# A change to a kernel

A Trainium2 kernel in raw Bass. Each change is traced through the code before it is run; then its result is given, and at the end why.

## The inputs

From the reference program:

~~~python
D_MODEL = 1024
BATCH = 1
SEQ = 512
DEPTH = 2
D_MIX = 1024
M_HEADS = 4
M_HEAD_DIM = 96
M_WIDTH = M_HEADS * M_HEAD_DIM
M_CHUNK = 128
CONV_WIDTH = 4
A_HEADS = 6
A_NOPE = 64
A_ROPE = 32
A_QK_DIM = A_NOPE + A_ROPE
A_V_DIM = 64
A_WIDTH = A_HEADS * A_V_DIM
A_Q_RANK = 256
A_KV_RANK = 128
ROPE_THETA = 10000.0
Q_BLOCK = 128
C_GROUPS = 4
C_GROUP_DIM = 64
C_WIDTH = C_GROUPS * C_GROUP_DIM
C_CHUNK = 128
IN_SIZES = (M_WIDTH, M_WIDTH, M_WIDTH, M_WIDTH, M_HEADS, M_HEADS,
            A_Q_RANK, A_KV_RANK, A_ROPE, C_WIDTH, C_WIDTH)
D_IN = 4 * M_WIDTH + 2 * M_HEADS + A_Q_RANK + A_KV_RANK + A_ROPE + 2 * C_WIDTH
N_GROUPS = 4
EXPERTS_PER_GROUP = 8
N_EXPERTS = N_GROUPS * EXPERTS_PER_GROUP
TOP_K = 2
D_EXPERT = 256
MOE_BLOCK = 256
EPS = 1e-6
N_MEM = 256
HEAD_DIM = 64
ROT_DIM = HEAD_DIM // 4
ROPE_THETA_2 = 500000.0
NEG_INF = -1e30
N_MIXERS = 3
A_HEADS_2 = D_MODEL // HEAD_DIM
A_WIDTH_2 = A_HEADS_2 * HEAD_DIM
A_PATTERNS = ((128, 1), (512, 4), (2048, 16))
def setup_inputs(seed=0):
    out = dict(first_inputs(seed))
    for name, value in second_inputs(seed + 1).items():
        if name != "x":
            out[name + "_2"] = value
    return out
def setup_inputs(seed=0):
    import zlib
    import numpy as np
    out = dict(_drawn_inputs(seed))
    spreads = {}
    factors = {'m_conv_b': 3.65,
     'a_q_norm': 4.406,
     'a_kv_norm': 2.764,
     'a_q_head_norm': 5.742,
     'a_k_head_norm': 4.276,
     'c_v_norm': 8.0,
     'c_b_s': 2.912,
     'ffn_norm': 3.095,
     'b_group': 8.0,
     'b_expert': 5.574,
     'b_lam_q1_2': 64.0,
     'b_lam_k1_2': 64.0,
     'b_lam_q2_2': 200.0,
     'b_lam_k2_2': 8.0,
     'mem_pre_g_2': 3.049,
     'ffn_post_g_2': 3.163,
     'b_sub_g_2': 19.262}
    for name, (base, spread) in spreads.items():
        noise = np.random.default_rng([zlib.crc32(name.encode()), seed]).standard_normal(out[name].shape)
        drawn = base * np.exp(spread * noise) if base else spread * noise
        out[name] = jnp.asarray(drawn.astype(out[name].dtype))
    for name, factor in factors.items():
        out[name] = (out[name] * factor).astype(out[name].dtype)
    return out
~~~

## The kernel

This version passes the check below. Parts that the changes do not touch are left out, as marked.

~~~python
import concourse.bass as bass
from concourse import mybir
from contextlib import ExitStack
P = 128
D = 1024
S = 512
TT = S // P
KC = D // P
LAYERS = 2
BANK = 512
EPS = 1e-6
M_HEADS, M_DIM = 4, 96
# ... lines 13 to 60 left out
def program(nc, a):
# ... lines 62 to 66 left out
    with ctx:
# ... lines 68 to 85 left out
        ps = ctx.enter_context(nc.psum_tensor("ps", [P, 8, BANK], f32))
# ... lines 87 to 151 left out
        def take(engine, what, n=1):
# ... lines 153 to 1600 left out
        UNITS = KC * TT
        def dilated_pe(pe):
# ... lines 1603 to 1633 left out
            def output(n):
                c, t = divmod(n, TT)
                pe.wait_ge(l_probT_act, n + 1)
                pe.wait_ge(l_probT_dve, n + 1)
                if t == 0 and c:
                    pe.wait_ge(l_out_read, c)
                for s in range(TT):
                    for j in range(2):
                        at = 2 * D + c * P + j * HD
                        m = T.matmul(ps[j * HD:(j + 1) * HD, 6, t * P:(t + 1) * P], qkv[:, s, at:at + HD],
                                     l_probT[n % 4][:, j, s, :], start=s == 0, stop=s == TT - 1)
                m.then_inc(l_out, 1)
            turn_q(0)
            turn_k(0)
            for i in range(UNITS + 3):
                if i < UNITS:
                    scores(i)
                if 0 <= i - 2 < UNITS:
# ... lines 1652 to 1656 left out
                if 0 <= i - 3 < UNITS:
                    output(i - 3)
        def dilated_dve(dve):
# ... lines 1660 to 1683 left out
            for i in range(UNITS + 2):
                if i < UNITS:
                    masked(i)
                if 0 <= i - 1 < UNITS:
# ... lines 1688 to 1690 left out
                if 0 <= i - 2 < UNITS:
                    copy_probs(i - 2)
        def dilated_act(act):
# ... lines 1694 to 1709 left out
            def finish(c):
                act.wait_ge(l_out, (c + 1) * TT)
                A.activation(featv[:, c, :], ps[:, 6, :], ACT.Copy).then_inc(l_out_read, 1)
            queries(0)
            for i in range(UNITS + 3):
                if i < UNITS:
# ... lines 1716 to 1718 left out
                if 0 <= i - 2 < UNITS:
                    copy_probs(i - 2)
                if i >= 6 and i % TT == 2:
                    finish(i // TT - 1)
        def dilated_pool(pool):
            for n in range(UNITS):
                pool.wait_ge(l_inverted, n + 1)
                for j in range(2):
                    op = G.tensor_scalar(l_prob[n % 4][:, j, :], l_prob[n % 4][:, j, :], l_rinv[:, n % 4, j:j + 1], 1.0,
                                         ALU.mult, ALU.mult)
                op.then_inc(l_scaled, 1)
        def dilated(name, eng, l):
            if name == "pe":
                reads_settled(name, eng)
                eng.wait_ge(rotated, l + 1)
                mix_settled(name, eng, l)
                dilated_pe(eng)
            if name == "dve":
                eng.wait_ge(par2_loaded[1], 32)
                dilated_dve(eng)
            if name == "act":
                dilated_act(eng)
            if name == "pool":
                dilated_pool(eng)
        neg_lam = stat[:, 200:201]
        d_qT, d_kT = [view(tmp, i * 1024, S) for i in range(2)], [view(tmp, i * 1024 + 512, S) for i in range(2)]
        d_prob = [view(tmp, 2048 + i * 1024, 2, S) for i in range(4)]
        d_diff = [view(tmp, 6144 + i * 512, S) for i in range(2)]
        d_probT = [view(tmp, 7168 + i * 512, TT, P) for i in range(3)]
        d_junk = [view(tmp, 8704 + i * P, P) for i in range(6)]
        d_nmax, d_rsum, d_rinv = view(stat, 0, 4, 2), view(stat, 8, 4, 2), view(stat, 16, 4, 2)
        d_plain, d_small = view(stat, 32, 2, TT), view(stat, 40, 2, TT)
        d_roots, d_large, d_fits, d_factor = (view(stat, 48 + 16 * i, 2, 2, TT) for i in range(4))
        Q0, U0 = KC, UNITS
        def differential_pe(pe, l):
            def turn_q(c):
                if c:
                    pe.wait_ge(l_kT_ready, Q0 + c)
                if c >= 5:
                    pe.wait_ge(d_outT, c - 4)
                for t in range(TT):
                    m = T.transpose(ps[:, 7, t * P:(t + 1) * P], qkv[:, t, c * P:(c + 1) * P], ident)
                m.then_inc(l_q_turned, 1)
            def turn_k(c):
                pe.wait_ge(l_qT_ready, Q0 + c + 1)
                for t in range(TT):
                    m = T.transpose(ps[:, 7, t * P:(t + 1) * P], qkv[:, t, D + c * P:D + (c + 1) * P], ident)
                m.then_inc(l_k_turned, 1)
            def turn_out(c):
                pe.wait_ge(d_out_scaled, c + 1)
                pe.wait_ge(l_kT_ready, Q0 + min(c + 5, KC))
                if c:
                    pe.wait_ge(d_outT, c)
                for t in range(TT):
                    m = T.transpose(ps[:, 7, t * P:(t + 1) * P], qkv[:, t, c * P:(c + 1) * P], ident)
                m.then_inc(d_out_turned, 1)
            def scores(n):
                c, t = divmod(n, TT)
                if t == 0:
                    pe.wait_ge(l_kT_ready, Q0 + c + 1)
                if n >= 2:
                    pe.wait_ge(l_probs, U0 + n - 1)
                for j in range(2):
                    h = slice(j * HD, (j + 1) * HD)
                    m = T.matmul(ps[:, (n % 2) * 2 + j, :], d_qT[c % 2][h, t * P:(t + 1) * P], d_kT[c % 2][h, :],
                                 start=True, stop=True)
                m.then_inc(l_scores, 1)
            def turn_diff(n):
                pe.wait_ge(d_mixed, n + 1)
                if n:
                    pe.wait_ge(d_probT_ready, n)
                for s in range(TT):
                    m = T.transpose(ps[:, 4, s * P:(s + 1) * P], d_diff[n % 2][:, s * P:(s + 1) * P], ident)
                m.then_inc(d_turned, 1)
            def output(n):
                c, t = divmod(n, TT)
                pe.wait_ge(d_probT_ready, n + 1)
                if n >= 2:
                    pe.wait_ge(d_read, n - 1)
                for s in range(TT):
                    m = T.matmul(ps[:, 5 + n % 2, 0:P], d_probT[n % 3][:, s, :], qkv[:, s, 2 * D + c * P:2 * D + (c + 1) * P],
                                 start=s == 0, stop=s == TT - 1)
# ... lines 1801 to 1816 stand in the diff
                if i >= UNITS:
# ... lines 1818 to 1824 stand in the diff
                pe.wait_ge(d_outT, c + 1)
                if c < KC - 1:
                    for t in range(TT):
                        out_products(pe, t, (c,))
        def differential_dve(dve, l):
            def keys(c):
                dve.wait_ge(l_k_turned, Q0 + c + 1)
                if c >= 2:
                    dve.wait_ge(l_scores, U0 + (c - 1) * TT)
                V.tensor_copy(d_kT[c % 2], ps[:, 7, :]).then_inc(l_kT_ready, 1)
            def maximum(n):
                dve.wait_ge(l_scores, U0 + n + 1)
                if n >= 4:
                    dve.wait_ge(l_probs, U0 + n - 3)
                V.tensor_reduce(d_nmax[:, n % 4, :], ps[:, (n % 2) * 2:(n % 2) * 2 + 2, :], AX.X, ALU.max,
                                negate=True).then_inc(d_max, 1)
            def invert(n):
                dve.wait_ge(l_probs, U0 + n + 1)
                if n >= 4:
                    dve.wait_ge(d_weighed, n - 3)
                V.reciprocal(d_rinv[:, n % 4, :], d_rsum[:, n % 4, :]).then_inc(l_inverted, 1)
            def mixed(n):
                dve.wait_ge(d_weighed, n + 1)
                if n >= 2:
                    dve.wait_ge(d_turned, n - 1)
                V.scalar_tensor_tensor(out=d_diff[n % 2], in0=d_prob[n % 4][:, 0, :], scalar=d_rinv[:, n % 4, 0:1],
                                       in1=d_prob[n % 4][:, 1, :], op0=ALU.mult, op1=ALU.add).then_inc(d_mixed, 1)
            def finish(n):
                c, t = divmod(n, TT)
                dve.wait_ge(l_out, U0 + n + 1)
                V.tensor_copy(qkv[:, t, c * P:(c + 1) * P], ps[:, 5 + n % 2, 0:P]).then_inc(d_read, 1)
            def square_sum(n):
                c, t = divmod(n, TT)
                o = qkv[:, t, c * P:(c + 1) * P]
                dve.wait_ge(d_read, n + 1)
                V.tensor_scalar(d_junk[n % 2], o, 1e15, -1e15, ALU.min, ALU.max)
                dve.drain()
                V.tensor_tensor_reduce(out=d_junk[4 + n % 2], in0=d_junk[n % 2], in1=d_junk[n % 2], scale=1.0, scalar=0.0, op0=ALU.mult, op1=ALU.add,
                                       accum_out=d_plain[:, c % 2, t:t + 1])
            def chunk_sums(c):
                k = c % 2
                if c >= 2:
                    dve.wait_ge(d_out_scaled, c - 1)
                dve.drain()
                V.tensor_scalar(d_roots[:, k, 0, :], d_plain[:, k, :], 1.0 / P, None, ALU.mult)
                dve.wait_ge(d_squared, (c + 1) * TT)
                V.tensor_scalar(d_large[:, k, 0, :], d_small[:, k, :], 2.0 ** -60, None, ALU.is_ge)
                V.tensor_scalar(d_fits[:, k, 0, :], d_small[:, k, :], 2.0 ** -4, 2.0 ** -66, ALU.is_lt, ALU.mult)
# ... lines 1873 to 1879 stand in the diff
                    keys(i // TT + 1)
                if 0 <= i - 1 < UNITS:
# ... lines 1882 to 1893 stand in the diff
                if c >= 2:
                    act.wait_ge(l_scores, U0 + (c - 1) * TT)
                A.activation(d_qT[c % 2], ps[:, 7, :], ACT.Copy, scale=float(HD) ** -0.5).then_inc(l_qT_ready, 1)
            def expo(n):
                act.wait_ge(d_max, n + 1)
                if n >= 4:
                    act.wait_ge(d_mixed, n - 3)
                for j in range(2):
                    op = A.activation(d_prob[n % 4][:, j, :], ps[:, (n % 2) * 2 + j, :], ACT.Exp, bias=d_nmax[:, n % 4, j:j + 1],
                                      accum_out=d_rsum[:, n % 4, j:j + 1])
                op.then_inc(l_probs, 1)
            def copy_diff(n):
                act.wait_ge(d_turned, n + 1)
                if n >= 3:
                    act.wait_ge(l_out, U0 + n - 2)
                A.activation(d_probT[n % 3], ps[:, 4, :].rearrange("p (s q) -> p s q", s=TT), ACT.Copy).then_inc(d_probT_ready, 1)
            def square(n):
                c, t = divmod(n, TT)
                act.wait_ge(d_read, n + 1)
                if t == 0 and c >= 2:
                    act.wait_ge(d_sums, c - 1)
                if n >= 2:
                    act.wait_ge(d_squared, n - 1)
                A.activation(d_junk[2 + n % 2], qkv[:, t, c * P:(c + 1) * P], ACT.Square, scale=2.0 ** -66,
                             accum_out=d_small[:, c % 2, t:t + 1]).then_inc(d_squared, 1)
            def copy_out(c):
# ... lines 1920 to 1934 stand in the diff
                copy_out(c)
        def differential_pool(pool):
            def weigh(n):
                pool.wait_ge(l_inverted, U0 + n + 1)
                G.tensor_tensor(out=d_rinv[:, n % 4, 1:2], in0=neg_lam, in1=d_rinv[:, n % 4, 1:2], op=ALU.mult)
                pool.drain()
                G.tensor_scalar(d_prob[n % 4][:, 1, :], d_prob[n % 4][:, 1, :], d_rinv[:, n % 4, 1:2], 1.0,
                                ALU.mult, ALU.mult).then_inc(d_weighed, 1)
            def roots(c):
                k = c % 2
                plain = d_roots[:, k, 0, :]
                pool.wait_ge(d_sums, c + 1)
                G.tensor_scalar(plain, plain, EPS, None, ALU.add)
                pool.drain()
                both = d_roots[:, k].rearrange("p a t -> p (a t)")
                G.tensor_tensor(out=both, in0=both, in1=bcast(stat[:, 255:256], [P, 2 * TT]), op=ALU.pow)
            def choose_root(c):
                k = c % 2
                plain, far, factor = d_roots[:, k, 0, :], d_roots[:, k, 1, :], d_factor[:, k, 0, :]
                pool.drain()
                G.tensor_tensor(out=far, in0=far, in1=d_fits[:, k, 0, :], op=ALU.mult)
                pool.drain()
                G.tensor_tensor(out=far, in0=far, in1=plain, op=ALU.subtract)
                pool.drain()
                G.tensor_tensor(out=far, in0=far, in1=d_large[:, k, 0, :], op=ALU.mult)
                pool.drain()
                G.tensor_tensor(out=factor, in0=plain, in1=far, op=ALU.add)
            def scale_out(c):
                k = c % 2
                pool.drain()
                for t in range(TT):
                    o = qkv[:, t, c * P:(c + 1) * P]
                    m = G.tensor_scalar(o, o, d_factor[:, k, 0, t:t + 1], 1.0 - LAM_INIT, ALU.mult, ALU.mult)
                m.then_inc(d_out_scaled, 1)
            pool.wait_ge(lam_ready, 1)
# ... lines 1970 to 1981 stand in the diff
                scale_out(c)
        def difference_weight(name, eng):
            lam = p2(1, "lam").rearrange("p (a w) -> p a w", a=4)
            pair = stat[:, 201:203]
            if name == "dve":
                V.tensor_tensor(lam[:, 0, :], lam[:, 0, :], lam[:, 1, :], ALU.mult)
                V.tensor_tensor(lam[:, 2, :], lam[:, 2, :], lam[:, 3, :], ALU.mult)
                eng.drain()
                V.tensor_reduce(stat[:, 201:202], lam[:, 0, :], AX.X, ALU.add)
                V.tensor_reduce(stat[:, 202:203], lam[:, 2, :], AX.X, ALU.add).then_inc(lam_sums, 1)
            if name == "act":
                eng.wait_ge(lam_sums, 1)
                A.activation(pair, pair, ACT.Exp).then_inc(lam_exps, 1)
            if name == "dve":
                eng.wait_ge(lam_exps, 1)
                V.tensor_tensor(neg_lam, stat[:, 202:203], stat[:, 201:202], ALU.subtract)
                eng.drain()
                V.tensor_scalar(neg_lam, neg_lam, -LAM_INIT, None, ALU.add).then_inc(lam_ready, 1)
        def differential(name, eng, l):
            if name == "pe":
                reads_settled(name, eng)
                eng.wait_ge(rotated, l + 1)
                mix_settled(name, eng, l)
                differential_pe(eng, l)
            if name == "dve":
                differential_dve(eng, l)
            if name == "act":
                differential_act(eng, l)
            if name == "pool":
                differential_pool(eng)
        LO, HI = slice(0, S // 2), slice(S // 2, S)
        LOW_K, HIGH_K = slice(0, KC // 2), slice(KC // 2, KC)
        quarters = [view(wk, i * 256, 256) for i in range(8)] + [view(rows, i * 256, 256) for i in range(4)]
        feat_diff = [view(big, i * 1024, KC // 2, 256) for i in range(4)]
        w_sum = [[view(big, 4096 * (1 + b) + i * 1024, KC // 2, 256) for i in range(4)] for b in range(2)]
        mix_feat_sum = [view(tmp, i * 1024, KC // 2, 256) for i in range(4)]
        mix_w_diff = [view(tmp, 4096 + i * 1024, KC // 2, 256) for i in range(4)]
        mix_staged = [view(tmp, 8192 + i * 256, 256) for i in range(8)]
        STAGES = ("mix", "query", "gate", "down")
        FAST = {"mix": 10, "query": 2, "gate": FC - 2, "down": 4}
        UP_FULL, SILU = {k: 7 for k in STAGES}, {"mix": 3, "query": 3, "gate": 5, "down": 5}
        HIDDEN, ADDED = {"mix": 4, "query": 4, "gate": 6, "down": 4}, {k: 3 for k in STAGES}
        SUMS = {"mix": 6, "query": 2, "gate": FC // 2, "down": DOWN_SLOTS}
        def stage_base(per, halves, l, stage):
            each = [per[k] * FAST[k] // halves for k in STAGES]
            return l * sum(each) + sum(each[:STAGES.index(stage)])
        def g_full(stage, l, n, i):
            return LAYERS * PAIRS + stage_base(UP_FULL, 2, l, stage) + 7 * (n // 2) + 4 * (n % 2) + i + 1
        def g_act(stage, l, n, i):
            return LAYERS * PAIRS + stage_base(SILU, 1, l, stage) + SILU[stage] * n + i + 1
        def g_dve(stage, l, n, i):
            return LAYERS * PAIRS + stage_base(HIDDEN, 1, l, stage) + HIDDEN[stage] * n + i + 1
        def g_pool(stage, l, n, i):
            return stage_base(ADDED, 1, l, stage) + 3 * n + i + 1
        def g_sums(stage, l, b):
            return l * sum(SUMS.values()) + sum(SUMS[k] for k in STAGES[:STAGES.index(stage)]) + b + 1
        def form_differences(dve, b11, b12, b21, b22, into):
            t1, t2, t3, t4 = into
            V.tensor_tensor(t1, b12, b11, ALU.subtract)
            V.tensor_tensor(t3, b22, b12, ALU.subtract)
            dve.drain()
            V.tensor_tensor(t2, b22, t1, ALU.subtract)
            dve.drain()
            return V.tensor_tensor(t4, b21, t2, ALU.subtract)
        def form_sums(dve, a11, a12, a21, a22, into):
            s1, s2, s3, s4 = into
            V.tensor_tensor(s1, a21, a22, ALU.add)
            V.tensor_tensor(s3, a11, a21, ALU.subtract)
            dve.drain()
            V.tensor_tensor(s2, s1, a11, ALU.subtract)
            dve.drain()
            return V.tensor_tensor(s4, a12, s2, ALU.subtract)
        def differences(dve, w, into):
            lo, hi = w[:, LOW_K, :], w[:, HIGH_K, :]
            form_differences(dve, lo[:, :, LO], lo[:, :, HI], hi[:, :, LO], hi[:, :, HI], into).then_inc(blocks_summed, 1)
        def sums(dve, w, into):
            lo, hi = w[:, LOW_K, :], w[:, HIGH_K, :]
            form_sums(dve, lo[:, :, LO], hi[:, :, LO], lo[:, :, HI], hi[:, :, HI], into).then_inc(blocks_summed, 1)
        def weight_sums(dve, n, w, b):
            dve.wait_ge(w_loaded[n % 2], 16 * (n // 2 + 1))
# ... lines 2062 to 2242 left out
        def out_products(pe, t, ks):
            for k in ks:
                assert k == begun["next"][t]
                m = T.matmul(begun["banks"][t], featv[:, k, t * P:(t + 1) * P], begun["w"][:, k, :], start=k == 0, stop=k == KC - 1)
                begun["next"][t] = k + 1
            return m
        def out_projection(name, eng, l, post, nxt, attended=False):
# ... lines 2250 to 2256 left out
            for half in range(2):
# ... lines 2258 to 2263 left out
                for t in range(TT):
                    if name == "pe" and going:
                        out_products(eng, t, range(begun["next"][t], KC)).then_inc(bank_full, 1)
# ... lines 2267 to 2392 left out
        def memory_attention_pe(pe, l):
# ... lines 2394 to 2409 left out
            def output(h):
                pe.wait_ge(x_probT, u0 + (h + 1) * TT)
                if h >= 2:
                    pe.wait_ge(x_out_read, h0 + h - 1)
                for j in range(2):
                    for s in range(MT):
                        m = T.matmul(ps[:, 4 + 2 * (h % 2) + j, :], m_v[:, s, h * X_DIM + j * P:h * X_DIM + (j + 1) * P],
                                     x_probTs[h % 2][:, s, :], start=s == 0, stop=s == MT - 1)
                m.then_inc(x_out, 1)
# ... lines 2419 to 2421 left out
            for i in range(X_UNITS + 3):
# ... lines 2423 to 2428 left out
                if i == X_UNITS:
# ... lines 2430 to 2432 left out
                    out_products(pe, 0, range(4))
                    out_products(pe, 1, range(4))
                if i == X_UNITS + 1:
                    pe.wait_ge(x_out_read, h0 + 3)
                    out_products(pe, 0, (4, 5))
                    out_products(pe, 2, range(6))
                if i >= 6 and i % TT == 2:
                    output(i // TT - 1)
                if i == X_UNITS + 2:
                    out_products(pe, 1, (4, 5))
                    out_products(pe, 3, range(6))
# ... lines 2444 to 2460 left out
        def memory_attention_act(act, l):
# ... lines 2462 to 2475 left out
            def finish(h):
                act.wait_ge(x_out, h0 + h + 1)
                A.activation(featv[:, 2 * h:2 * h + 2, :], ps[:, 4 + 2 * (h % 2):6 + 2 * (h % 2), :], ACT.Copy).then_inc(x_out_read, 1)
            for i in range(X_UNITS + 4):
# ... lines 2480 to 2483 left out
                if i >= 7 and i % TT == 3:
                    finish(i // TT - 1)
# ... lines 2486 to 2693 left out
        def down_outputs(name, eng, l, half, sets, end, buf, post, y0, j0, nxt):
# ... lines 2695 to 2710 left out
            def square(g):
                n = 2 * half + g
                for i in range(2):
                    tile = 2 * g + i
                    if i:
                        eng.wait_ge(hidden_ready, g_dve("down", l, n, D_C21))
                        eng.wait_ge(outer_added, g_pool("down", l, n, D_C22))
                        eng.wait_ge(silu_ready, g_act("down", l, n, D_SQUARE))
                    else:
                        eng.wait_ge(hidden_ready, g_dve("down", l, n, D_C12))
                        if n:
                            eng.wait_ge(silu_ready, g_act("down", l, n - 1, D_SQUARE + 1))
                    A.activation(view(par[l], PAR2["mix_post"][0] + 1536, 512), buf[:, tile, cols], ACT.Square, scale=float(D) ** -0.5,
                                 accum_out=y_ss(y0 + tile)[:, half:half + 1]).then_inc(silu_ready, 1)
# ... lines 2725 to 2772 left out
            if name == "act":
                copy_plain(0)
                copy_outer(0)
                square(0)
# ... lines 2777 to 2783 left out
                square(1)
# ... lines 2785 to 2908 left out
        def run(name, eng):
# ... lines 2910 to 2955 left out
            for l in range(LAYERS):
                mix_projection(name, eng, l)
                if l == 0:
                    dilated(name, eng, l)
                    qkv_free[0] = (l_out, UNITS)
# ... lines 2961 to 2976 left out
        d_out_turned, d_outT = sem("d_out_turned"), sem("d_outT")
# ... lines 2978 to 3157 left out
~~~

## The check

Each version is built for the chip and then run in the instruction-level simulator with its race detector on. The run must end, and the outputs must be finite and agree with the reference within bounds. A version can fail by a data race, a semaphore race, a deadlock, NaN or inf, wrong values, a read of memory that it has not written, or a refusal by the build. The simulator fills memory that was never written with NaN and refuses most reads of bytes that still belong to an earlier tile.

## Change 1, to the kernel above

~~~diff
--- before.py
+++ after.py
@@ -1801,16 +1801,16 @@
                 m.then_inc(l_out, 1)
             turn_q(0)
             turn_k(0)
-            for i in range(UNITS + 4):
+            for i in range(UNITS + 5):
                 if i < UNITS:
                     scores(i)
-                if 0 <= i - 4 < UNITS:
-                    output(i - 4)
+                if 0 <= i - 5 < UNITS:
+                    output(i - 5)
                 if i % TT == 1 and i // TT + 1 < KC:
                     turn_q(i // TT + 1)
                 if i % TT == 2 and i // TT + 1 < KC:
                     turn_k(i // TT + 1)
-                if i % TT == 0 and i >= 16:
+                if i % TT == 0 and 16 <= i <= UNITS:
                     turn_out(i // TT - 4)
                 if 0 <= i - 3 < UNITS:
                     turn_diff(i - 3)
@@ -1818,7 +1818,8 @@
                     if i == UNITS:
                         pe.wait_ge(l_probs, U0 + UNITS)
                         out_begin(pe)
-                    out_products(pe, i - UNITS, range(4))
+                    if i < UNITS + TT:
+                        out_products(pe, i - UNITS, range(4))
             for c in range(4, KC):
                 if c > 4:
                     turn_out(c)
@@ -1873,7 +1874,7 @@
                 V.tensor_scalar(d_roots[:, k, 1, :], d_small[:, k, :], 2.0 ** -60, 1.0 / P, ALU.max, ALU.mult)
                 dve.drain().then_inc(d_sums, 1)
             keys(0)
-            for i in range(UNITS + 6):
+            for i in range(UNITS + 7):
                 if i < UNITS:
                     maximum(i)
                 if i % TT == 2 and i // TT + 1 < KC:
@@ -1882,12 +1883,12 @@
                     invert(i - 1)
                 if 0 <= i - 2 < UNITS:
                     mixed(i - 2)
-                if 0 <= i - 5 < UNITS:
-                    finish(i - 5)
                 if 0 <= i - 6 < UNITS:
-                    square_sum(i - 6)
-                if i >= 9 and (i - 6) % TT == 3:
-                    chunk_sums((i - 6) // TT)
+                    finish(i - 6)
+                if 0 <= i - 7 < UNITS:
+                    square_sum(i - 7)
+                if i >= 10 and (i - 7) % TT == 3:
+                    chunk_sums((i - 7) // TT)
         def differential_act(act, l):
             def queries(c):
                 act.wait_ge(l_q_turned, Q0 + c + 1)
@@ -1920,15 +1921,15 @@
                 act.wait_ge(d_out_turned, c + 1)
                 A.activation(featv[:, c, :], ps[:, 7, :], ACT.Copy, scale=p2(l, "sub_g")).then_inc(d_outT, 1)
             queries(0)
-            for i in range(UNITS + 10):
+            for i in range(UNITS + 7):
                 if i < UNITS:
                     expo(i)
                 if i % TT == 1 and i // TT + 1 < KC:
                     queries(i // TT + 1)
                 if 0 <= i - 3 < UNITS:
                     copy_diff(i - 3)
-                if 0 <= i - 6 < UNITS:
-                    square(i - 6)
+                if 0 <= i - 7 < UNITS:
+                    square(i - 7)
                 if i % TT == 0 and 16 <= i <= UNITS:
                     copy_out(i // TT - 4)
             for c in range(KC - 3, KC):
@@ -1970,12 +1971,13 @@
             for n in range(UNITS + 1):
                 if n < UNITS:
                     weigh(n)
-                if n >= 10 and n % TT == 2:
-                    roots((n - 10) // TT)
                 if n >= 11 and n % TT == 3:
-                    choose_root((n - 11) // TT)
+                    roots((n - 11) // TT)
                 if n >= 12 and n % TT == 0:
-                    scale_out((n - 12) // TT)
+                    choose_root((n - 12) // TT)
+                if n >= 13 and n % TT == 1:
+                    scale_out((n - 13) // TT)
+            scale_out(KC - 3)
             for c in range(KC - 2, KC):
                 roots(c)
                 choose_root(c)
~~~

### Trace

1. The diff, hunk by hunk. UNITS = 32, TT = 4, KC = 8.
 - PE loop: 36 trips become 37. `output` lags 5 instead of 4 (banks 5/6, `d_probT`, `l_out`). `turn_out` gains an upper bound (bank 7).
 - PE tail: `out_products(pe, i - UNITS, range(4))` is guarded by `i < UNITS + TT`.
 - DVE loop: 38 trips become 39. `finish` lags 6, `square_sum` lags 7, and `chunk_sums` moves a trip later (`d_read`, `d_plain`, `d_sums`).
 - ACT loop: 42 trips become 39. `square` lags 7 (`d_small`, `d_squared`).
 - Pool: `roots`, `choose_root` and `scale_out` each move a trip later, and a separate `scale_out(KC - 3)` follows the loop (`d_roots`, `d_factor`, `d_out_scaled`).

2. Coverage of the PE loop. `output` runs at i = 5..36, so n = 0..31. `turn_diff` runs at i = 3..34. `turn_out` runs at i = 16, 20, 24, 28, 32, so c = 0..4, and i = 36 is excluded. Without that bound, c = 5 would be turned twice, as the tail `if c > 4: turn_out(c)` covers 5..7. `out_products` runs at i = 32..35 with t = 0..3. At i = 36 the guard skips t = 4. The assertion `k == begun["next"][t]` then sees 4, 5, 6 in the tail. Every count matches.

3. Does `d_probT` (three slots) still hold with one more unit in flight? `copy_diff(n)` waits for `l_out` at `U0 + n - 2`, which is `output(n - 3)` complete. That output is in PE trip n+2, and `turn_diff(n)` is in trip n+3. At n = 3, slot 0 is rewritten after `output(0)` (trip 5), while `turn_diff(3)` is in trip 6. `turn_diff(n)` also waits for `d_probT_ready` n, meaning `copy_diff(n-1)`, which needs `output(n-4)` from trip n+1. For n = 31: `output(28)` is in trip 33 and `turn_diff(31)` in trip 34. There is neither an overwrite nor a cycle, but a lag of 6 would place `output(n-3)` in the same trip.

4. Banks 5/6. `output(n)` in PE trip n+5 waits for `d_read` n-1, which is `finish(n-2)` in DVE trip n+4. That DVE trip needs `maximum(n+4)` (scores in PE trip n+4) and `mixed(n+2)`, which needs `turn_diff(n)` in PE trip n+3. All precede PE trip n+5. `finish(n)` waits for `l_out` at `U0 + n + 1` and reads the bank that `output(n+1)` does not write. A PE write beside a DVE read in one bank and quadrant would be the collision named in the Trainium skill's PSUM page; the two waits keep them apart.

5. DVE trips. `finish` runs at 6..37 and `square_sum` at 7..38. `chunk_sums` runs at i = 10, 14, ..., 38, giving (i-7)//4 = 0..7. At i = 10, `square_sum(3)` comes first in the same trip and the `dve.drain()` in `chunk_sums` precedes the read of `d_plain`. The junk buffer alternates by n, with a drain inside each `square_sum`, so its reuse two units later follows a drain.

6. Can ACT and DVE block each other over `d_squared`? `chunk_sums(c)` in DVE trip 10+4c waits for (c+1)*4, which is `square(4c+3)` in ACT trip 4c+10. Before it, ACT needs `expo(4c+10)`, fed by `maximum` earlier in the same DVE trip. It also needs `copy_diff(4c+7)`, fed by `turn_diff(4c+7)` in PE trip 4c+10. That trip's PE work needs `finish(4c+3)` (DVE trip 4c+9), `mixed(4c+7)` (DVE 4c+9), and at most `turn_k`, which waits for `queries` of ACT trip 4c+9. `square(4c+3)` itself needs `d_read` from DVE trip 4c+9. No edge returns to the waiting `chunk_sums`. For c = 7, ACT trip 38 is the last of range(39), so shrinking from 42 loses nothing: `square(31)` is still issued.

7. `d_small` reuse: `square(4c)` waits for `d_sums` at c-1, which is `chunk_sums(c-2)` in DVE trip 4c+2. ACT reaches it in trip 4c+7. The increment sits on `dve.drain()`, after the reads. This closes.

8. Pool coverage with n = 0..32. `roots` at 11, 15, ..., 31 gives c = 0..5. `choose_root` at 12, ..., 32 gives 0..5. `scale_out` at 13, ..., 29 gives 0..4. The added `scale_out(KC - 3)` gives 5, and the loop over 6 and 7 follows. Each chunk is scaled once and in order, so `d_out_scaled` reaches 8.

9. Pool ordering. `roots(c)` waits for `d_sums` c+1 (DVE trip 10+4c). `weigh(11+4c)` just before it already needed `invert` of DVE trip 12+4c. The `pow` output is next read by `choose_root` after `pool.drain()`, and `d_factor` is read after the drain in `scale_out`. `choose_root(c+1)` writes the other parity of `d_factor`. DVE rewriting `d_roots`, `d_large` and `d_fits` for c+2 waits for `d_out_scaled` at c+1, behind every Pool read of that parity. The later `weigh` calls touch other bytes.

10. Does the later `scale_out` deadlock with `turn_out`? `turn_out(c)` in PE trip 16+4c needs `scale_out(c)` in Pool trip 13+4c, after `weigh(13+4c)`. That needs `invert` in DVE trip 14+4c, hence `finish(7+4c)` of DVE trip 13+4c (`output` in PE trip 12+4c), `keys` (`turn_k` in PE trip 14+4c) and scores of trip 14+4c. All come before PE trip 16+4c, leaving about two trips of margin. `scale_out(5)` is awaited only after the PE loop, and by `chunk_sums(7)` in DVE trip 38. Its inputs end at DVE trip 32.

11. Bank 7 and the features. `turn_out(4)` in trip 32 waits for `d_outT` 4, so `featv` chunks 0..3 exist before `out_products(..., range(4))`. `copy_out(c)` in ACT trip 16+4c sits after `copy_diff(13+4c)`. The matching `turn_diff` was in the same PE trip but after `turn_out`, and the PE does not wait for `d_outT` c+1 until trip 17+4c, in `turn_q(c+5)`, so there is no cycle. The tail `copy_out(5..7)` follows `square(31)`, which needs `output(31)` of PE trip 36, ahead of `turn_out(5)`.

12. `qkv` bytes. `scale_out(c)` overwrites columns that ACT `square` and DVE `square_sum` read; both are behind `d_sums`. `finish` writes the q columns of c long after `turn_q(c)`, whose result feeds the scores it depends on. `output` reads the v columns only.

13. Moved tail: `output(31)` into bank 6 now comes after the first output products. `out_begin` and its banks are left out. The code waits for `l_probs` U0+32 there, which frees score banks 0..3. Banks 5/6 were already live beside it in trips 32..35. Later stages on PE follow the wait for `d_outT` 8, which depends through the chunk sums on `finish(31)`. Uses of `tmp` by hidden stages cannot be judged.

14. Weighing: no printed wait becomes unreachable, no buffer loses its guard, and each unit and chunk is issued once. The riskiest access is `copy_diff(n)` into the three-slot `d_probT`, closed by `act.wait_ge(l_out, U0 + n - 2)` with `output(n-3)` one PE trip earlier than `turn_diff(n)`. The forecast is a pass.

Verdict before the run: it passes the check (chance of passing: 93 in 100).

### Result

The version passed the check. It also gave the right result on a Trainium2 chip.

## Why change 1 passed

A near version failed with a data race:

~~~text
PsumBankConflict: PSUM bank conflict (core 0): Activation READ(ps) and the earlier PE WRITE(ps) both use PSUM bank 7, partitions 0-31, and nothing orders them: the earlier instruction is PE instruction #5830 and engine Activation is only synchronized with PE instructions through #5822.
Prior Instruction I-8770 :  PE Matmult out=[dt.float32@ps_set+3968:[[4096, 128], [1, 128]]] in=[dt.float32@cst_set:[[3923, 128], [1, 128]], dt.float32@big_set+9856:[[12288, 128], [1, 128]]] start_tensor_calc=True stop_tensor_calc=True is_transpose=True tile_size=(128, 128) tile_position=(0, 0)  update:S[d_out_turned]++1
[cut]
~~~

From that version to this one:

~~~diff
--- before.py
+++ after.py
@@ -1811,5 +1811,5 @@
                 if i % TT == 2 and i // TT + 1 < KC:
                     turn_k(i // TT + 1)
-                if i % TT == 0 and i >= 16:
+                if i % TT == 0 and 16 <= i <= UNITS:
                     turn_out(i // TT - 4)
                 if 0 <= i - 3 < UNITS:
~~~

The place most easily broken is the PE loop's extra trip. With `range(UNITS + 5)` the PE reaches i = 36, where `i % TT == 0` holds. The old test `i >= 16` would call `turn_out(5)` there, and the tail's `if c > 4: turn_out(c)` calls it again. The bound `16 <= i <= UNITS` keeps the loop to c = 0..4.

The near version lacks only that bound. Its first `turn_out(5)` raises `d_out_turned` to 6, which satisfies `act.wait_ge(d_out_turned, c + 1)` in `copy_out(5)`. The second waits for `d_outT` 5, meaning `copy_out(4)`, so nothing orders its writes with the ACT read of `ps[:, 7, :]`.

The message fits: ps+3968 is 7 × 512 + 384, bank 7 at t = 3, with an update of `d_out_turned`. PE #5822 is likely the first call's last transpose. Four output products for c = 4 and four transposes lead to #5830. The rule, from the message and the Trainium skill's PSUM page, is that two engines must be ordered on one bank and quadrant. The near version on a chip: not run.

The trace in hindsight. The forecast was right. Step 2 decided it: it runs `turn_out` at 16, 20, 24, 28, 32 and says that without the bound "c = 5 would be turned twice". It stops at the count and does not name the consequence, the unordered read of bank 7 by `copy_out(5)`; the near run supplies that. Step 14 ranks `d_probT` as riskiest, and its guard, counted in step 3, recounts correctly. Step 13 rested on left-out lines for `out_begin`, its banks and later uses of `tmp`; the pass settles that doubt for the simulator, and the separate chip run gave the right result.

To carry over. When a software-pipelined loop gains a trip, evaluate every modulo-guarded call in it at the new last index against the tail that issues the same work, because a duplicate producer can satisfy the consumer's wait early and then overwrite the bank being read.
